# A change to a kernel

A Trainium2 kernel in raw Bass. Each change is traced through the code before it is run; then its result is given, and at the end why.

## The inputs

From the reference program:

~~~python
D_MODEL = 1024
BATCH = 1
SEQ = 256
DEPTH = 1
N_MEM = 256
EPS = 1e-6
MLSTM_HEADS = 4
MLSTM_HEAD_DIM = D_MODEL // MLSTM_HEADS
MLSTM_DIM = MLSTM_HEADS * MLSTM_HEAD_DIM
MLSTM_CHUNK = 128
CONV_WIDTH = 4
SGU_GROUPS = 8
SGU_GROUP_DIM = D_MODEL // SGU_GROUPS
SGU_DIM = SGU_GROUPS * SGU_GROUP_DIM
SGU_CHUNK = 128
N_BRANCH = 2
IN_WIDTHS = (2 * MLSTM_DIM, MLSTM_DIM, MLSTM_DIM, MLSTM_HEADS, MLSTM_HEADS, SGU_DIM, SGU_DIM, N_BRANCH * D_MODEL)
IN_DIM = sum(IN_WIDTHS)
SPLIT_POINTS = tuple(int(s) for s in np.cumsum(IN_WIDTHS)[:-1])
XATTN_HEADS = 4
XATTN_HEAD_DIM = D_MODEL // XATTN_HEADS
XATTN_DIM = XATTN_HEADS * XATTN_HEAD_DIM
MOE_GROUPS = 4
EXPERTS_PER_GROUP = 8
N_EXPERTS = MOE_GROUPS * EXPERTS_PER_GROUP
MOE_TOPK = 2
EXPERT_FF = D_MODEL // 2
MOE_BLOCK = 128
GRID_W = 64
CTX_LEN = 256
D_HYENA = 512
HYENA_ORDER = 2
FILTER_EMB = 33
FILTER_WIDTH = 64
FILTER_TARGET = 1e-2
FAST_DECAY_PCT = 0.3
SLOW_DECAY_PCT = 1.5
N_HEADS = 4
HEAD_DIM = 64
def setup_inputs(seed=0):
    out = dict(first_inputs(seed))
    for name, value in second_inputs(seed + 1).items():
        if name != "x":
            out[name + "_2"] = value
    return out
def setup_inputs(seed=0):
    import zlib
    import numpy as np
    out = dict(_drawn_inputs(seed))
    spreads = {}
    factors = {'norm_mix_g': 3.42,
     'b_gate': 8.0,
     'conv_b': 48.899,
     'mh_norm_g': 4.691,
     'sgu_norm_g': 5.064,
     'b_s': 4.104,
     'norm_x_g': 7.07,
     'norm_mem_g': 8.0,
     'b_rg': 64.0,
     'b_re': 37.744,
     'norm_f_g': 8.532,
     'b_ada_2': 3.325,
     'g_mix_post_2': 34.407,
     'g_ffn_pre_2': 2.725,
     'g_ffn_post_2': 36.074,
     'hy_conv_b_2': 28.69,
     'hy_f_b1_2': 18.183,
     'hy_f_b2_2': 19.125,
     'hy_f_b3_2': 4.639,
     'hy_f_freq_2': 25.343,
     'lambda_q1_2': 3.177,
     'lambda_k1_2': 170.824,
     'att_subln_g_2': 39.624,
     'norm_moe_g': 8.0,
     'w_rg': 3.051,
     'w_re': 3.004,
     'w1': 2.82,
     'g_mix_pre_2': 2.772,
     'hy_f_w1_2': 3.161,
     'hy_f_w2_2': 2.89,
     'hy_f_w3_2': 3.025,
     'lambda_q2_2': 8.0,
     'lambda_k2_2': 64.0}
    for name, (base, spread) in spreads.items():
        noise = np.random.default_rng([zlib.crc32(name.encode()), seed]).standard_normal(out[name].shape)
        drawn = base * np.exp(spread * noise) if base else spread * noise
        out[name] = __import__('jax').numpy.asarray(drawn.astype(out[name].dtype))
    for name, factor in factors.items():
        out[name] = (out[name] * factor).astype(out[name].dtype)
    return out
~~~

## The kernel

This version passes the check below. Parts that the changes do not touch are left out, as marked.

~~~python
from collections import deque
from contextlib import ExitStack
import concourse.bass as bass
from concourse import mybir
ALU = mybir.AluOpType
ACT = mybir.ActivationFunctionType
AX_X = mybir.AxisListType.X
F32 = mybir.dt.float32
F32R = mybir.dt.float32r
I32 = mybir.dt.int32
P = 128
D = 1024
KD = D // P
N = 256
NT = N // P
# ... lines 16 to 25 left out
DHY = 512
DV = 128
DFF = 2816
FC = DFF // P
# ... lines 30 to 81 left out
    before = len(units)
# ... lines 83 to 102 left out
def two_blocks(nc, w, out):
# ... lines 104 to 118 left out
    with ExitStack() as ctx:
        def sb(name, shape, dt=F32):
            return ctx.enter_context(nc.sbuf_tensor(name, shape, dt))
        def sem(name):
            return ctx.enter_context(nc.semaphore(name))
        def both(name, shape):
            with ExitStack() as given_back:
                plain = given_back.enter_context(nc.sbuf_tensor(name, shape, F32))
# ... lines 127 to 129 left out
        arena, arena_parts = both("arena", [P, 16384])
        actT, actT_parts = both("actT", [P, KD, N])
        rows = sb("rows", [P, 4, D])
        ident = sb("ident", [P, P])
        ones = sb("ones", [P, P])
        before = sb("before", [P, P])
# ... lines 136 to 138 left out
        eps = sb("eps", [P, 1])
# ... lines 140 to 143 left out
        stat = sb("stat", [P, 64])
# ... lines 145 to 159 left out
        PS = [ctx.enter_context(nc.psum_tensor(f"bank{b}", [P, 512], F32)) for b in range(8)]
        def at(o, n):
            return arena[:, o:o + n]
        def tiles(o, t, n):
            return arena[:, o:o + t * n].rearrange("p (t n) -> p t n", t=t)
# ... lines 165 to 198 left out
        hatH = tiles(0, NT, D)
# ... lines 200 to 214 left out
        G2 = tiles(12288, NT, 2 * D)
        P12 = actT[:].rearrange("p k n -> p (k n)").rearrange("p (b i n) -> p b i n", b=2, i=2)
        aT = arena[:, 9216:10240].rearrange("p (b j n) -> p b j n", b=2, j=4)
        O = tiles(2048, NT, DHY)
        Oc = tiles(3072, NT, DHY)
        comb2 = tiles(5120, NT, D)
        hat1 = tiles(5120, NT, D)
        mixed = tiles(0, NT, D)
        ffT = tiles(4096, FC, N)
        ffs = tiles(9728, 2, 512)
        def high_place(p):
            return ring_parts[:, p // 4, 1024 * (p % 4):1024 * (p % 4 + 1)]
        def split_tiles(high, low, k=KD):
# ... lines 228 to 231 left out
        ctx_parts = [actT_parts, split_tiles(0, 10240)[1]]
        hT_place = AT[SLOT["hT"]]
        hT_parts = [ring_parts[:, hT_place, o:o + KD * N].rearrange("p (k n) -> p k n", k=KD) for o in (0, KD * N)]
        hT_plain = ring[:, hT_place, KD * N:2 * KD * N].rearrange("p (k n) -> p k n", k=KD)
        zT_parts = split_tiles(0, 1024, 4)
        oT_parts = split_tiles(10240, 11264, 4)
        comb2T_parts = split_tiles(7168, 9216)
        ff_plain = tiles(12288, KD, N)
        ff_parts = split_tiles(2048, 12288)
        def ff_high(f):
            if f < 8:
                return arena_parts[:, f * N:(f + 1) * N]
            if f < 14:
                return arena_parts[:, 10752 + (f - 8) * N:10752 + (f - 7) * N]
            return arena_parts[:, 14336 + (f - 14) * N:14336 + (f - 13) * N]
# ... lines 247 to 252 stand in the diff
        hid1 = work[0:64, 384:640]
        hid65 = work[0:65, 384:640]
        hidt = arena[0:64, 13312:13568]
        def ada_parts(j):
            base = 3072 if j < 4 else 12288 if j < 7 else 9216
            return at(base + 512 * (j % 2), 512)
        bank_full = [sem(f"bank_full{b}") for b in range(8)]
        part_read = sem("part_read")
# ... lines 261 to 266 stand in the diff
        s = {}
        for name in ("E_ready G_ready O_rms On_ready SVn_ready Y_ready Z_ready a_ready choice_ready "
                     "comb2_ready comb_ready consts count_ready gmoe_in ctx_in decay_cols dexp dmax down filt_arg "
# ... lines 270 to 276 stand in the diff
                "sel", "gate", "gathered", "gated", "upped", "turned", "down", "scattered",
                "xg", "gt", "h13", "sil", "hid", "y0", "y1", "low0", "low1", "acc")}
            m["loaded"] = [sem(f"{tag}_loaded{r}") for r in range(R + 1)]
# ... lines 280 to 304 left out
            def did(ins, on=None, hold=True):
                which, value = on if isinstance(on, tuple) else (chain if on is None else on, None)
                ins.then_inc(which, 1)
                if value is None:
                    value = count[id(which)] = count.get(id(which), 0) + 1
                if hold:
                    eng.wait_ge(which, value)
            return did
        JOB = {}
        SPLIT = []
        PART_END = []
        UNIT_END = {}
        def full(eng, name):
            b, n = JOB[name]
            eng.wait_ge(bank_full[b], n + 1)
            return PS[b]
        def emptied(eng, *names):
            for name in names:
                b, n = JOB[name]
                eng.wait_ge(bank_free[b], n + 1)
        def jobs_of(tag, a, b=None, between="_"):
            return [f"{tag}{i}" for i in range(a)] if b is None else [f"{tag}{i}{between}{j}" for i in range(a) for j in range(b)]
        def free(name):
            return bank_free[JOB[name][0]], JOB[name][1] + 1
        @block.tensor
        def _(pe):
            jobs, given, reading, quarters, uses = [0], [], [None], [0], [0] * 8
            high_places = deque(4 * R + q for q in range(4))
            last_in = {place: None for place in high_places}
            def take(name, bank=None):
                b = jobs[0] % 8 if bank is None else bank
                if bank is None:
                    jobs[0] += 1
                n = uses[b]
                JOB[name] = (b, n)
                uses[b] += 1
                if n:
                    pe.wait_ge(bank_free[b], n)
                return PS[b]
            def give(name, mm):
                mm.then_inc(bank_full[JOB[name][0]], 1)
                given.append(JOB[name])
            def unit(name, k, n, part=0):
                i = reading[0] = SLOT[name]
                r = AT[i]
                pe.wait_ge(unit_loaded[r], 16 * PARTS_UP_TO[i])
# ... lines 351 to 382 stand in the diff
                    PART_END.append((bank_full[given[-1][0]], given[-1][1] + 1))
                else:
                    quarters[0] += 1
                    mm.then_inc(part_read, 1)
                    PART_END.append((part_read, quarters[0]))
                if q == 3:
                    UNIT_END[SLOT[name]] = PART_END[-1]
            def split_quarter(name, q, acts, jobs, kn=KD, banks=None):
                if q == 0:
                    for n, (job, _) in enumerate(jobs):
                        take(job, None if banks is None else banks[n])
                quarter_ready(name, q)
                wts = weights(name, q, kn)
                for job, places in jobs:
                    mm = three_terms(PS[JOB[job][0]], places, q, acts, wts, kn)
# ... lines 398 to 405 stand in the diff
            def split_tokens(tag, name, acts):
                split_product(name, acts, token_jobs(tag))
            def split_features(tag, name, acts):
                split_product(name, acts, [(f"{tag}_{c}", [(j * N, N, None, (2 * c + j) * P) for j in range(2)]) for c in range(2)])
            def turn(names, src, hats=None, tiles_of=range(NT)):
                for t in tiles_of:
                    n = 2 * t
                    if hats is not None:
                        pe.wait_ge(s["norm_hat"], hats + t + 1)
                    for g in range(src.shape[2] // 512):
                        ps = take(names[n])
                        for j in range(4):
                            mm = pe.transpose(ps[:, j * P:(j + 1) * P], src[:, t, (4 * g + j) * P:(4 * g + j + 1) * P], ident[:])
                        give(names[n], mm)
                        n += 1
            def token_major(tag, lhs, wts, kn, t_list=(0, 1)):
# ... lines 422 to 439 left out
            def ada_part(j):
# ... lines 441 to 443 left out
                wts = unit(f"ada{j}", KD, 512)
                ps = take(f"adaA{j}")
                for k in range(KD):
                    g = k % 4
                    mm = pe.matmul(ps[32 * g:32 * g + 32, :], scT[:, k, :], wts[:, k, :], start=(k < 4), stop=(k >= 4),
                                   skip_group_check=True)
# ... lines 450 to 462 left out
            pe.wait_ge(act_low, 4)
# ... lines 464 to 531 left out
            for j in range(4):
                if j == 0:
                    pe.wait_ge(act_low, 8)
# ... lines 535 to 557 left out
            pe.wait_ge(act_low, 12)
# ... lines 559 to 652 left out
            pe.wait_ge(s["wroute_in"], 64)
# ... lines 654 to 695 left out
            def up(n, j):
# ... lines 697 to 703 left out
                mm.then_inc(moe["upped"], 1)
# ... lines 705 to 710 left out
            def down(n):
                w2u = [loaded(n, 3 * j + 2).rearrange("p (k n) -> p k n", k=KF) for j in range(2)]
                reach(pe, moe["hid"], 2 * n + 2)
                for half in range(2):
                    reach(pe, moe[f"low{half}"], n)
                    for k in range(KF):
                        for j in range(2):
                            mm = pe.matmul(PS[4 + half][j * C:(j + 1) * C, :], hidT[:, j, k, :],
                                           w2u[j][:, k, half * 512:(half + 1) * 512], start=(k == 0), stop=(k == KF - 1),
                                           skip_group_check=True)
# ... lines 721 to 768 left out
            gather(0, 0)
            gather(0, 1)
            spectrum(6, 6)
# ... lines 772 to 783 stand in the diff
                for i in range(3):
                    ps = take(f"utok{t}{i}")
                    for j in range(4):
                        mm = pe.transpose(ps[:, j * P:(j + 1) * P], uT[:, 4 * i + j, t * P:(t + 1) * P], ident[:])
                    give(f"utok{t}{i}", mm)
            def filler(name, *qs):
                tag = {"p3": "p3", "p5": "p5", "p6": "gg0", "p7": "gg1", "p8": "gg2", "p9": "gg3"}[name]
                for q in qs:
                    split_quarter(name, q, hT_parts, token_jobs(tag), banks=(6, 7))
            def bank(name):
                while jobs[0] % 8 in (6, 7):
                    jobs[0] += 1
                return take(name)
# ... lines 797 to 879 left out
            UNIT_END[SLOT["hT"]] = PART_END[-1]
            for q in range(4):
                place = 4 * hT_place + q
                high_places.append(place)
                last_in[place] = "hT"
            def wide_jobs(tag):
# ... lines 886 to 901 stand in the diff
                for job, places in wide[0:2]:
                    mm = three_terms(PS[JOB[job][0]], places, q, oT_parts, weights("attup", q, 4), 4)
# ... lines 904 to 909 stand in the diff
                        if q == 3:
                            give(job, mm)
                        quarter_read("attup", q, mm, q == 3)
                if job == wide[2][0]:
                    give(job, mm)
                    pe.wait_ge(s["comb2_ready"], 2)
                    turn([f"c2T{i}" for i in range(4)], comb2, tiles_of=(0,))
            def mixed_out(t):
                pe.wait_ge(act_low, 26 + 2 * t)
                for j in range(2):
                    take(f"mo{j}_{t}")
                    for q in range(4):
                        if t == 0:
                            quarter_ready(f"mo{j}", q)
                        mm = three_terms(PS[JOB[f"mo{j}_{t}"][0]], [(0, 512, t, 0)], q, comb2T_parts, weights(f"mo{j}", q, KD), KD)
                        if q == 3:
                            give(f"mo{j}_{t}", mm)
                        if t:
                            quarter_read(f"mo{j}", q, mm, q == 3)
                        if t and j == 1 and q == 1:
                            turn([f"fT{i}" for i in range(4)], hat1, hats=12, tiles_of=(0,))
                    if t == 0 and j == 0:
                        pe.wait_ge(s["comb2_ready"], 4)
# ... lines 933 to 941 stand in the diff
            def down_chunk(f, t, half):
                high, low = weights(f"dn{f // 4}", f % 4, 4)
                for n, (act_f, wts) in enumerate(((ff_high(f), high), (ff_high(f), low), (ff_low(f), high))):
                    mm = pe.matmul(accs[t][half][:], act_f[:, t * P:(t + 1) * P], wts[:, 0, half * 512:(half + 1) * 512],
# ... lines 946 to 952 stand in the diff
                        for half in range(2):
                            mm = down_chunk(f, t, half)
                    quarter_read(f"dn{f // 4}", f % 4, mm)
            for t in range(NT):
                for half in range(2):
                    for f in range(FC - 4, FC):
                        mm = down_chunk(f, t, half)
                    give(f"dn{half}_{t}", mm)
        def quarter(n):
            name, q, place, before_it = SPLIT[n]
            r = AT[SLOT[name]]
            return ring[:, r, 1024 * q:1024 * (q + 1)], ring_parts[:, r, 1024 * q:1024 * (q + 1)], high_place(place)
# ... lines 965 to 968 left out
        def _(dve):
            did = chained(dve, dve_chain)
            inverses, lows, act_lows = [0], [0], [0]
            def split_low(count=4):
                for _ in range(count):
                    n = lows[0]
                    lows[0] += 1
                    if n < len(SPLIT):
                        src, low, high = quarter(n)
                        dve.wait_ge(high_ready, n + 1)
                        dve.tensor_tensor(low, src, high, ALU.subtract).then_inc(low_ready, 1)
            def split_activations(parts, plain=actT, which=range(4)):
                for i in which:
                    act_lows[0] += 1
                    dve.wait_ge(act_high, act_lows[0])
                    dve.tensor_tensor(eighth(i, parts[1]), eighth(i, plain), eighth(i, parts[0]), ALU.subtract).then_inc(act_low, 1)
            def split_banks(names, parts, places):
                for name, place in zip(names, places):
                    ps = full(dve, name)
                    act_lows[0] += 1
                    dve.wait_ge(act_high, act_lows[0])
                    low, high = parts[1][place], parts[0][place]
                    did(dve.tensor_tensor(low, ps[:].rearrange("p (k n) -> p k n", k=4), high, ALU.subtract), free(name))
                    dve.sem_inc(act_low, 1)
# ... lines 993 to 1023 left out
            dve.wait_ge(s["x_in"], 16)
# ... lines 1025 to 1229 left out
            for h in range(H):
                ps = full(dve, f"xs{h}")
                did(dve.tensor_reduce(stat[:, 8:10], ps[:].rearrange("p (t n) -> p t n", t=2), AX_X, ALU.max))
                did(dve.tensor_scalar(stat[:, 10:12], stat[:, 8:10], -(DH ** -0.5), None, ALU.mult), s["xmax"])
                dve.wait_ge(s["xexp"], 2 * (h + 1))
# ... lines 1235 to 1294 left out
            dve.wait_ge(s["wroute_in"], 64)
# ... lines 1296 to 1345 left out
            def xg(n, half):
# ... lines 1347 to 1349 left out
                dve.tensor_tensor(xgT[:, 4 * half:4 * half + 4].rearrange("p k b c -> p k (b c)"),
                                  PS[half][:].rearrange("p (k c) -> p k c", k=KD // 2), g8, ALU.mult).then_inc(moe["xg"], 1)
# ... lines 1352 to 1356 left out
            def low(n, half):
# ... lines 1358 to 1360 left out
                dve.scalar_tensor_tensor(out=yB[1][:, c], in0=PS[4 + half][:], scalar=slot_gate, in1=yB[0][:, c],
                                         op0=ALU.mult, op1=ALU.subtract).then_inc(moe[f"low{half}"], 1)
            def acc(n):
                for half in range(2):
                    for t in range(NT):
# ... lines 1366 to 1368 left out
                        dve.tensor_tensor(xs, xs, PS[6 + t][:], ALU.add).then_inc(moe["acc"], 1)
# ... lines 1370 to 1407 left out
            for t in range(NT):
                inv = inverse_rms()
                did(dve.scalar_tensor_tensor(out=x[:, t, :], in0=x[:, t, :], scalar=inv, in1=rows[:, 0, :],
                                             op0=ALU.mult, op1=ALU.mult), s["x_new"])
# ... lines 1412 to 1422 stand in the diff
                    a = v[:, t, :].rearrange("p (c d) -> p c d", d=64)
                    b = work[:, 0:512].rearrange("p (c d) -> p c d", d=64)
                    a4 = v[:, t, :].rearrange("p (c r h d) -> p (c r) h d", r=2, h=2, d=16)
                    b4 = work[:, 0:512].rearrange("p (c r h d) -> p (c r) h d", r=2, h=2, d=16)
                    for hf in range(2):
                        for r in range(2):
                            sn = rope[:, 1, t, r * 32 + hf * 16:r * 32 + hf * 16 + 16].unsqueeze(1).broadcast_to([P, 8, 16])
                            did(dve.tensor_tensor(b4[:, r::2, hf, :], a4[:, r::2, 1 - hf, :], sn, ALU.mult), hold=(hf == 1 and r == 1))
                    did(dve.tensor_tensor(a, a, rope[:, 0, t, :].unsqueeze(1).broadcast_to([P, 8, 64]), ALU.mult))
                    did(dve.tensor_tensor(a, a, b, ALU.add), s["rope_done"])
            hw = col2("hy_conv_w_2").rearrange("p (w c) -> p w c", w=3)
            hb = col2("hy_conv_b_2")
            def convolve3(j):
                name = f"hy{j // 2}_{j % 2}"
# ... lines 1437 to 1490 left out
            def tile_places(k):
                return [(slice(None), slice(0, 4), slice(t * P, (t + 1) * P)) for t in range(NT)]
# ... lines 1493 to 1510 left out
            def attended(n):
                h, t = divmod(n, NT)
                ps = full(dve, f"do{n}")
                did(dve.tensor_scalar(O[:, t, h * DV:(h + 1) * DV], ps[:, 0:DV], columns(n)[4][:, 0:1], None, ALU.mult), free(f"do{n}"))
# ... lines 1515 to 1522 left out
                if n:
                    attended(n - 1)
# ... lines 1525 to 1531 stand in the diff
            split_low(2)
            dve.wait_ge(s["O_rms"], 2)
            did(dve.reciprocal(stat[:, 48:56], stat[:, 32:40]))
            did(dve.tensor_tensor(stat[:, 48:56], stat[:, 48:56], stat[:, 40:48], ALU.mult))
            for n in range(H * NT):
                h, t = divmod(n, NT)
                o = O[:, t, h * DV:(h + 1) * DV]
# ... lines 1539 to 1545 stand in the diff
                    nm = f"hyo{half}_{t}"
                    ps = full(dve, nm)
                    g = G2[:, t, half * 512:(half + 1) * 512]
                    did(dve.tensor_tensor(g, g, ps[:], ALU.mult), free(nm))
            def combined(t):
                dve.wait_ge(s["G2_ready"], 3 + t)
                for half in range(2):
                    nm = f"atto{half}_{t}"
                    ps = full(dve, nm)
                    g = G2[:, t, D + half * 512:D + (half + 1) * 512]
                    c = comb2[:, t, half * 512:(half + 1) * 512]
                    did(dve.tensor_tensor(g, g, ps[:], ALU.mult), free(nm))
                    did(dve.tensor_tensor(c, g, G2[:, t, half * 512:(half + 1) * 512], ALU.add), s["comb2_ready"])
# ... lines 1559 to 1563 left out
            split_banks(["c2T0", "c2T1"], comb2T_parts, eighths(0))
# ... lines 1565 to 1567 left out
            split_banks(["c2T2", "c2T3"], comb2T_parts, eighths(1))
            split_low(1)
            def post(tag, t, row, dst):
                inv = inverse_rms()
                for half in range(2):
                    name = f"{tag}{half}_{t}"
                    c = slice(half * 512, (half + 1) * 512)
                    did(dve.scalar_tensor_tensor(out=dst[:, t, c], in0=PS[JOB[name][0]][:], scalar=inv, in1=rows[:, row, c],
                                                 op0=ALU.mult, op1=ALU.mult), free(name))
# ... lines 1577 to 1607 stand in the diff
            for t in range(NT):
                post("dn", t, 2, ended)
        @block.scalar
        def _(act):
            did = chained(act, act_chain)
            norms, highs = [0], [0]
            def split_high(count=4):
                for _ in range(count):
                    n = highs[0]
                    highs[0] += 1
                    if n < len(SPLIT):
                        src, low, high = quarter(n)
                        name, q, place, before_it = SPLIT[n]
                        if q == 0:
                            i = SLOT[name]
                            act.wait_ge(unit_loaded[AT[i]], 16 * PARTS_UP_TO[i])
                        if before_it == "hT":
                            act.wait_ge(*UNIT_END[SLOT["hT"]])
                        elif before_it is not None:
                            act.wait_ge(*PART_END[before_it])
                        act.activation(high, src, ACT.Copy).then_inc(high_ready, 1)
            def split_activations(names, parts, plain=actT, which=range(4)):
                for i in which:
                    emptied(act, names[i])
                    act.activation(eighth(i, parts[0]), eighth(i, plain), ACT.Copy).then_inc(act_high, 1)
            def split_banks(names, parts, places):
                for name, place in zip(names, places):
                    ps = full(act, name)
                    act.activation(parts[0][place], ps[:].rearrange("p (k n) -> p k n", k=4), ACT.Copy).then_inc(act_high, 1)
# ... lines 1637 to 1642 left out
            def rms_of_banks(tag, t, junk):
                n = norms[0]
                norms[0] += 1
                sums = stat[:, 2 * t:2 * t + 2]
                for half in range(2):
                    ps = full(act, f"{tag}{half}_{t}")
                    did(act.activation(junk[:, t, half * 512:(half + 1) * 512], ps[:], ACT.Square, accum_out=sums[:, half:half + 1]))
                did(act.activation(msq[:, n, 0:1], sums[:, 0:1], ACT.Identity, bias=sums[:, 1:2]))
                did(act.activation(msq[:, n, 0:1], msq[:, n, 0:1], ACT.Sqrt, scale=1.0 / D, bias=eps[:, 0:1]), s["norm_rms"])
            act.wait_ge(s["consts"], 9)
            act.wait_ge(s["x_in"], 16)
# ... lines 1654 to 1760 left out
            for h in range(H):
                act.wait_ge(s["xmax"], h + 1)
# ... lines 1763 to 1768 left out
                act.sem_inc(free(f"xs{h}")[0], 1)
# ... lines 1770 to 1792 left out
            def gt(n):
# ... lines 1794 to 1797 left out
                act.activation(selT, PS[1][:, 0:N], ACT.Copy).then_inc(moe["gt"], 1)
            def h(n, j):
                reach(act, moe["upped"], 2 * n + j + 1)
                reach(act, moe["turned"], 2 * n)
                act.activation(h13[:, j, :].rearrange("p (k q) -> p k q", k=KF),
                               PS[2][:].rearrange("p (q k) -> p k q", k=KF), ACT.Copy).then_inc(moe["h13"], 1)
# ... lines 1804 to 1834 left out
            split_high(2)
            act.wait_ge(moe["acc"], 4 * PAIRS)
            rms(x, tiles(2048, NT, D))
            split_high(2)
            for t in range(NT):
                act.wait_ge(s["x_new"], t + 1)
# ... lines 1841 to 1847 stand in the diff
                    ps = full(act, name)
                    did(act.activation(dst[:, first + t, :], ps[:], ACT.Copy), free(name), hold=False)
            evicted("p4c", Kall, NT)
            split_high(6)
            evicted("p5c", Vall, NT)
            split_high(4 * 3 + 2)
            evicted("p4", Kall)
            for t in range(NT):
                for i in (1, 2):
                    ps = full(act, f"utok{t}{i}")
                    did(act.activation(UT[:, t, i * 512:(i + 1) * 512], ps[:], ACT.Copy), free(f"utok{t}{i}"), hold=False)
            split_high(6)
            evicted("p3", Q)
            split_high(4)
            evicted("p5", Vall)
            def tile_places(k):
                return [(slice(None), slice(0, 4), slice(t * P, (t + 1) * P)) for t in range(NT)]
# ... lines 1865 to 1874 left out
            def gate_columns(j):
                act.wait_ge(s["Y_ready"], 8)
                for t in range(NT):
                    nm = f"gg{j}_{t}"
                    ps = full(act, nm)
                    did(act.activation(G2[:, t, j * 512:(j + 1) * 512], ps[:], ACT.Copy), free(nm), hold=False)
            gate_columns(0)
            def exponentials(n):
# ... lines 1883 to 1886 left out
                for i in range(2):
                    nm = f"ds{n}{i}"
                    ps = full(act, nm)
                    did(act.activation(P12[:, n % 2, i, :], ps[:], ACT.Exp, scale=0.125, bias=stat[:, o + 2 + i:o + 3 + i],
                                       accum_out=stat[:, o + 4 + i:o + 5 + i]), s["dexp"])
                    act.sem_inc(free(nm)[0], 1)
            exponentials(0)
            for n in range(H * NT):
                if n + 1 < H * NT:
                    exponentials(n + 1)
                split_high(1)
                if n % 4 == 3:
                    gate_columns(1 + n // 4)
                ps = full(act, f"aT{n}")
# ... lines 1901 to 1907 stand in the diff
                o = Oc[:, t, h * DV:(h + 1) * DV]
                did(act.activation(o, o, ACT.Square, scale=OSCALE, accum_out=stat[:, 32 + n:33 + n]), s["O_rms"] if n == 7 else None)
# ... lines 1910 to 1925 stand in the diff
            split_banks(["c2T0", "c2T1"], comb2T_parts, eighths(0))
            split_high()
# ... lines 1928 to 1955 stand in the diff
            for t in range(NT):
                rms_of_banks("dn", t, tiles(12288, NT, D))
        @block.gpsimd
        def _(pool):
            did = chained(pool, pool_chain)
            pool.memset(eps[:], EPS).then_inc(s["consts"], 1)
            pool.memset(ones[:], 1.0).then_inc(s["consts"], 1)
            did(pool.memset(ident[:], 0.0))
# ... lines 1964 to 1966 left out
            pool.affine_select(out=ident[:], in_=ident[:], compare_op=ALU.not_equal, fill=1.0, base=0, pattern=[[-1, P]],
# ... lines 1968 to 1975 left out
            pool.memset(stat[:, :], 0.0).then_inc(s["consts"], 1)
# ... lines 1977 to 2010 left out
            pool.dma_start(wroute[:, :, 0:NG], w["w_rg"][0].rearrange("(p k) n -> p k n", p=P)).then_inc(s["wroute_in"], 16)
            pool.dma_start(wroute[:, :, NG:], w["w_re"][0].rearrange("(p k) n -> p k n", p=P)).then_inc(s["wroute_in"], 16)
            pool.dma_start(rbias[:, 0:NG], w["b_rg"].broadcast_to([P, NG])).then_inc(s["wroute_in"], 16)
            pool.dma_start(rbias[:, NG:], w["b_re"].broadcast_to([P, NE])).then_inc(s["wroute_in"], 16)
# ... lines 2015 to 2039 left out
        def _(sp):
            sp.dma_start(x[:], w["x"][0].rearrange("(t p) n -> p t n", p=P)).then_inc(s["x_in"], 16)
# ... lines 2042 to 2065 left out
            def computed(n):
                def wait(u):
                    if u % 3 == 2:
                        sp.wait_ge(moe["down"], 2 * n + 2)
                    else:
                        sp.wait_ge(moe["upped"], 2 * n + u // 3 + 1)
# ... lines 2072 to 2083 left out
            with sp.If(most > C):
# ... lines 2085 to 2087 left out
                sp.wait_ge(moe["upped"], NE * PASSES)
# ... lines 2089 to 2095 left out
            for t in range(NT):
                for half in range(2):
                    c = slice(half * 512, (half + 1) * 512)
                    sp.wait_ge(s["x_new"], 6 + 2 * t + half + 1)
# ... lines 2100 to 2141 left out
~~~

## The check

Each version is built for the chip and then run in the instruction-level simulator with its race detector on. The run must end, and the outputs must be finite and agree with the reference within bounds. A version can fail by a data race, a semaphore race, a deadlock, NaN or inf, wrong values, a read of memory that it has not written, or a refusal by the build. The simulator fills memory that was never written with NaN and refuses most reads of bytes that still belong to an earlier tile.

## Change 1, to the kernel above

~~~diff
--- before.py
+++ after.py
@@ -247,6 +247,8 @@
         def ff_low(f):
             return arena_parts[:, 4096 + f * N:4096 + (f + 1) * N]
         ended = tiles(2048, NT, D)
+        EARLY = 2
+        hidden_tok = tiles(4096, 2 * EARLY, 256)
         featT = work[0:33, 0:N]
         fw1 = work[0:33, 256:320]
         fw2 = work[0:64, 320:384]
@@ -261,6 +263,7 @@
         high_ready, low_ready = sem("high_ready"), sem("low_ready")
         act_high, act_low = sem("act_high"), sem("act_low")
         hidden_high, hidden_low = sem("hidden_high"), sem("hidden_low")
+        early_high, early_low = sem("early_high"), sem("early_low")
         bank_free = [sem(f"bank_free{b}") for b in range(8)]
         unit_loaded = [sem(f"unit_loaded{r}") for r in range(R + 1)]
         act_chain, dve_chain, pool_chain = sem("act_chain"), sem("dve_chain"), sem("pool_chain")
@@ -270,7 +273,7 @@
                      "filt_in hid_ones fw3_in filt_sin gate_rows hF_ready h_rms if_ready lam_dot lam_exp lam_in mem_in "
                      "misc_in norm_hat norm_rms out_stored p_ready qk_ready order_ready pick_ready G2_ready O_ms O_clamped rope_done rope_in "
                      "route_exp route_in rows1_in rows2_in rows_g rowsh_in rowsp_in sheet1_in sheet2_in silu_c "
-                     "upped wroute_in x_in x_new xexp xmax ").split():
+                     "gut_silu upped wroute_in x_in x_new xexp xmax ").split():
             s[name] = sem(name)
         def moe_sems(tag):
             m = {n: sem(f"{tag}_{n}") for n in (
@@ -351,32 +354,39 @@
                 return ring[:, r, part:part + k * n].rearrange("p (k n) -> p k n", k=k)
             def used(name=None):
                 UNIT_END[reading[0] if name is None else SLOT[name]] = (bank_full[given[-1][0]], given[-1][1] + 1)
-            def quarter_ready(name, q):
+            def quarter_high(name, q):
                 n = len(SPLIT)
                 place = high_places.popleft()
                 high_places.append(place)
                 SPLIT.append((name, q, place, last_in[place]))
                 last_in[place] = n
                 pe.wait_ge(high_ready, n + 1)
-                pe.wait_ge(low_ready, n + 1)
+            def quarter_at(name, q):
+                return max(n for n, entry in enumerate(SPLIT) if entry[:2] == (name, q))
+            def quarter_low(name, q):
+                pe.wait_ge(low_ready, quarter_at(name, q) + 1)
+            def quarter_ready(name, q):
+                quarter_high(name, q)
+                quarter_low(name, q)
             def weights(name, q, kn):
                 n = kn // 4
                 i = SLOT[name]
                 low = ring_parts[:, AT[i], 1024 * q:1024 * (q + 1)].rearrange("p (k n) -> p k n", k=n)
-                at_n = max(m for m, entry in enumerate(SPLIT) if entry[:2] == (name, q))
-                return high_place(SPLIT[at_n][2]).rearrange("p (k n) -> p k n", k=n), low
-            def three_terms(ps, places, q, acts, wts, kn):
+                return high_place(SPLIT[quarter_at(name, q)][2]).rearrange("p (k n) -> p k n", k=n), low
+            TERMS = ((0, 0), (0, 1), (1, 0))
+            HIGH_WEIGHTS, LOW_WEIGHTS = ((0, 0), (1, 0)), ((0, 1),)
+            def three_terms(ps, places, q, acts, wts, kn, terms=TERMS):
                 for o, width, tokens, c0 in places:
                     for k in range(kn // 4):
                         kk = kn // 4 * q + k
-                        for ha, hw in ((0, 0), (0, 1), (1, 0)):
+                        for ha, hw in terms:
                             act_k, w_k = acts[ha][:, kk], wts[hw][:, k]
                             if tokens is None:
                                 pair = w_k[:, c0:c0 + P], act_k
                             else:
                                 pair = act_k[:, tokens * P:(tokens + 1) * P], w_k[:, c0:c0 + width]
                             mm = pe.matmul(ps[:, o:o + width], *pair, start=(o == 0 and kk == 0 and ha + hw == 0),
-                                           stop=(kk == kn - 1 and ha == 1), skip_group_check=True)
+                                           stop=(kk == kn - 1 and (ha, hw) == terms[-1] and terms != HIGH_WEIGHTS), skip_group_check=True)
                 return mm
             def quarter_read(name, q, mm, given_at_end=False):
                 if given_at_end:
@@ -398,8 +408,10 @@
                     if q == 3:
                         give(job, mm)
                 quarter_read(name, q, mm, q == 3)
-            def split_product(name, acts, jobs, kn=KD):
+            def split_product(name, acts, jobs, kn=KD, between=None):
                 for q in range(4):
+                    if between is not None:
+                        between(q)
                     split_quarter(name, q, acts, jobs, kn)
             def token_jobs(tag):
                 return [(f"{tag}_{t}", [(0, 512, t, 0)]) for t in range(NT)]
@@ -772,12 +784,30 @@
             banks_free(*range(6))
             pass_program(pe, settle, step, alone, head_slot={pe.engine: 16})
             pe.wait_ge(act_low, 16)
-            split_tokens("p4c", "p4x", ctx_parts)
-            turn([f"hT{i}" for i in range(4)], hatH, hats=10)
-            split_tokens("p5c", "p5x", ctx_parts)
-            pe.wait_ge(act_low, 20)
+            p4c = token_jobs("p4c")
+            for job, _ in p4c:
+                take(job)
+            for q in range(2):
+                quarter_high("p4x", q)
+                for job, places in p4c:
+                    three_terms(PS[JOB[job][0]], places, q, ctx_parts, weights("p4x", q, KD), KD, HIGH_WEIGHTS)
+            for q in range(2):
+                quarter_low("p4x", q)
+                for job, places in p4c:
+                    mm = three_terms(PS[JOB[job][0]], places, q, ctx_parts, weights("p4x", q, KD), KD, LOW_WEIGHTS)
+                quarter_read("p4x", q, mm)
+            for q in range(2, 4):
+                split_quarter("p4x", q, ctx_parts, p4c)
+            def token_turn(q):
+                if q == 1:
+                    turn([f"hT{i}" for i in range(4)], hatH, hats=10)
+            split_product("p5x", ctx_parts, token_jobs("p5c"), between=token_turn)
+            def half_of_features(q):
+                if q in (0, 2):
+                    pe.wait_ge(act_low, 18 + q)
             for j in range(3):
-                split_features(f"hy{j}", f"p{j}", hT_parts)
+                split_product(f"p{j}", hT_parts, [(f"hy{j}_{c}", [(i * N, N, None, (2 * c + i) * P) for i in range(2)]) for c in range(2)],
+                              between=half_of_features if j == 0 else None)
             split_tokens("p4", "p4", hT_parts)
             emptied(pe, *jobs_of("hy", 3, 2))
             for t in range(NT):
@@ -886,16 +916,20 @@
                 return [(f"{tag}{half}_{t}", [(0, 512, t, 512 * half)]) for t in range(NT) for half in range(2)]
             emptied(pe, "zT0", "zT1")
             pe.wait_ge(act_low, 22)
-            split_product("hyup", zT_parts, wide_jobs("hyo"), 4)
-            pe.wait_ge(s["On_ready"], 8)
-            for t in range(NT):
-                ps = take(f"oT{t}")
-                for j in range(4):
-                    mm = pe.transpose(ps[:, j * P:(j + 1) * P], O[:, t, j * P:(j + 1) * P], ident[:])
-                give(f"oT{t}", mm)
+            def heads_turned(q):
+                if q == 3:
+                    pe.wait_ge(s["On_ready"], 8)
+                    for t in range(NT):
+                        ps = take(f"oT{t}")
+                        for j in range(4):
+                            mm = pe.transpose(ps[:, j * P:(j + 1) * P], O[:, t, j * P:(j + 1) * P], ident[:])
+                        give(f"oT{t}", mm)
+            while jobs[0] % 8:
+                jobs[0] += 1
+            split_product("hyup", zT_parts, wide_jobs("hyo"), 4, between=heads_turned)
             pe.wait_ge(act_low, 24)
             wide = wide_jobs("atto")
-            for job, _ in wide:
+            for job, _ in wide[0:2]:
                 take(job)
             for q in range(4):
                 quarter_ready("attup", q)
@@ -904,6 +938,7 @@
                     if q == 3:
                         give(job, mm)
             for job, places in wide[2:4]:
+                take(job)
                 for q in range(4):
                     mm = three_terms(PS[JOB[job][0]], places, q, oT_parts, weights("attup", q, 4), 4)
                     if job == wide[3][0]:
@@ -933,9 +968,40 @@
                         turn([f"c2T{i}" for i in range(4)], comb2, tiles_of=(1,))
             mixed_out(0)
             mixed_out(1)
+            def first_units(t, q, j, terms):
+                return three_terms(PS[JOB[f"gut{j}_{t}"][0]], [(0, 512, t, 0)], q, ff_parts, weights(f"gu{j}", q, KD), KD, terms)
+            for j in range(EARLY):
+                take(f"gut{j}_0")
+                for q in range(4):
+                    quarter_high(f"gu{j}", q)
+                    if j == 0 and q in (0, 2):
+                        pe.wait_ge(act_low, 29 + q // 2)
+                    first_units(0, q, j, HIGH_WEIGHTS)
             turn([f"fT{i}" for i in range(4)], hat1, hats=12, tiles_of=(1,))
-            pe.wait_ge(act_low, 32)
-            for j in range(FC // 2):
+            for j in range(EARLY):
+                for q in range(4):
+                    quarter_low(f"gu{j}", q)
+                    mm = first_units(0, q, j, LOW_WEIGHTS)
+                give(f"gut{j}_0", mm)
+            for j in range(EARLY):
+                take(f"gut{j}_1")
+                for q in range(4):
+                    if j == 0 and q in (0, 2):
+                        pe.wait_ge(act_low, 31 + q // 2)
+                    mm = first_units(1, q, j, TERMS)
+                    if q == 3:
+                        give(f"gut{j}_1", mm)
+                    quarter_read(f"gu{j}", q, mm, q == 3)
+            def hidden_turned(j):
+                emptied(pe, f"gut{j}_0", f"gut{j}_1")
+                ps = take(f"guT{j}")
+                for c in range(2):
+                    for t in range(NT):
+                        mm = pe.transpose(ps[:, c * N + t * P:c * N + (t + 1) * P], hidden_tok[:, 2 * j + t, c * P:(c + 1) * P], ident[:])
+                give(f"guT{j}", mm)
+            for j in range(EARLY, FC // 2):
+                if EARLY < j <= 2 * EARLY:
+                    hidden_turned(j - EARLY - 1)
                 split_product(f"gu{j}", ff_parts, [(f"{nm}{j}", [(c * N, N, None, 256 * i + c * P) for c in range(2)])
                                                    for i, nm in enumerate(("gate", "up"))])
             accs = [[take(f"dn{half}_{t}") for half in range(2)] for t in range(NT)]
@@ -946,7 +1012,10 @@
                                    start=(f == 0 and n == 0), stop=(f == FC - 1 and n == 2), skip_group_check=True)
                 return mm
             for f in range(FC):
-                pe.wait_ge(hidden_low, f // 2 + 1)
+                if f < 2 * EARLY:
+                    pe.wait_ge(early_low, f // 2 + 1)
+                else:
+                    pe.wait_ge(hidden_low, f // 2 + 1 - EARLY)
                 quarter_ready(f"dn{f // 4}", f % 4)
                 if f < FC - 4:
                     for t in range(NT):
@@ -1412,11 +1481,9 @@
             split_low(2)
             hat(hatH, x)
             split_low(2)
-            for n in range(4):
+            for n, settled in ((0, ()), (2, (0,)), (1, (2,)), (3, (1, 3))):
                 turned_modulated([f"hT{i}" for i in range(4)], hT_plain, 0, 0, 0, (n,))
-                if n:
-                    split_activations(hT_parts, hT_plain, (n - 1,))
-            split_activations(hT_parts, hT_plain, (3,))
+                split_activations(hT_parts, hT_plain, settled)
             split_low(6)
             def rotate(v, tiles_of=range(NT)):
                 for t in tiles_of:
@@ -1525,7 +1592,7 @@
             split_low(1)
             attended(H * NT - 1)
             did(dve.tensor_scalar(Oc, O, 2.0 ** 80, -2.0 ** 80, ALU.min, ALU.max), s["O_clamped"])
-            split_low(4)
+            split_low(3)
             dve.wait_ge(s["O_rms"], 1)
             did(dve.tensor_scalar(stat[:, 40:48], stat[:, 32:40], 2.0 ** 128 * OSCALE ** 2, OSCALE, ALU.is_lt, ALU.mult))
             did(dve.tensor_scalar(stat[:, 32:40], stat[:, 32:40], 1.0 / DV, EPS * OSCALE ** 2, ALU.mult, ALU.add), s["O_ms"])
@@ -1539,7 +1606,7 @@
                 did(dve.scalar_tensor_tensor(out=o, in0=o, scalar=stat[:, 48 + n:49 + n], in1=subg[:], op0=ALU.mult, op1=ALU.mult), s["On_ready"])
             split_low(2)
             split_banks(["oT0", "oT1"], oT_parts, tile_places(4))
-            split_low(2)
+            split_low(3)
             for t in range(NT):
                 dve.wait_ge(s["G2_ready"], t + 1)
                 for half in range(2):
@@ -1577,31 +1644,53 @@
                     did(dve.tensor_tensor(x[:, t, c], x[:, t, c], dst[:, t, c], ALU.add), s["x_new"], hold=False)
             fT = [f"fT{i}" for i in range(4)]
             post("mo", 0, 1, mixed)
+            split_low(1)
             hat(hat1, x, (0,))
-            split_low(2)
+            split_low(1)
             turned_modulated(fT, ff_plain, 2, 16, 0, (0, 1))
             split_activations(ff_parts, ff_plain, (0, 1))
-            split_low(2)
             post("mo", 1, 1, mixed)
+            split_low(1)
             hat(hat1, x, (1,))
+            split_low(1)
             turned_modulated(fT, ff_plain, 2, 16, 0, (2, 3))
             split_activations(ff_parts, ff_plain, (2, 3))
             split_low()
+            def first_hidden(j, t):
+                name = f"gut{j}_{t}"
+                dve.wait_ge(s["gut_silu"], EARLY * t + j + 1)
+                did(dve.tensor_tensor(hidden_tok[:, 2 * j + t, :], ffs[:, t, 256 * j:256 * (j + 1)], PS[JOB[name][0]][:, 256:512], ALU.mult),
+                    free(name), hold=False)
+            for j in range(EARLY):
+                first_hidden(j, 0)
+            split_low()
+            for j in range(EARLY):
+                first_hidden(j, 1)
+                split_low(2)
             dve.wait_ge(s["rowsh_in"], 32)
             did(dve.tensor_tensor(rows[:, 2, :], rows[:, 2, :], rows[:, 3, :], ALU.mult))
             def hidden_lows(j):
-                dve.wait_ge(hidden_high, 2 * (j + 1))
+                dve.wait_ge(hidden_high, 2 * (j + 1 - EARLY))
                 for f in (2 * j, 2 * j + 1):
                     ins = dve.tensor_tensor(ff_low(f), ffT[:, f, :], ff_high(f), ALU.subtract)
                 ins.then_inc(hidden_low, 1)
-            for j in range(FC // 2):
+            def early_lows(j):
+                ps = full(dve, f"guT{j}")
+                dve.wait_ge(early_high, 2 * (j + 1))
+                for c in range(2):
+                    did(dve.tensor_tensor(ff_low(2 * j + c), ps[:, c * N:(c + 1) * N], ff_high(2 * j + c), ALU.subtract),
+                        free(f"guT{j}") if c else None)
+                dve.sem_inc(early_low, 1)
+            for j in range(EARLY, FC // 2):
                 split_low()
                 emptied(dve, f"gate{j}")
                 ps = full(dve, f"up{j}")
                 did(dve.tensor_tensor(ffT[:, 2 * j:2 * j + 2, :], ffs[:, j % 2, :].rearrange("p (c n) -> p c n", c=2),
                                       ps[:].rearrange("p (c n) -> p c n", c=2), ALU.mult), free(f"up{j}"))
-                if j:
+                if j > EARLY:
                     hidden_lows(j - 1)
+                if EARLY < j <= 2 * EARLY:
+                    early_lows(j - EARLY - 1)
             split_low()
             hidden_lows(FC // 2 - 1)
             split_low(FC - 4)
@@ -1841,7 +1930,7 @@
                 rms(x, hatH, (t,))
             split_high(2)
             hT = [f"hT{i}" for i in range(4)]
-            split_activations(hT, hT_parts, hT_plain)
+            split_activations(hT, hT_parts, hT_plain, (0, 2, 1, 3))
             def evicted(tag, dst, first=0):
                 for t in range(NT):
                     name = f"{tag}_{t}"
@@ -1901,7 +1990,7 @@
                 if n >= 2:
                     full(act, f"do{n - 2}")
                 did(act.activation(aT[:, n % 2], ps[:].rearrange("p (k n) -> p k n", k=4), ACT.Copy), free(f"aT{n}"), hold=False)
-            split_high(2)
+            split_high(3)
             act.wait_ge(s["O_clamped"], 1)
             for n in range(H * NT):
                 h, t = divmod(n, NT)
@@ -1910,16 +1999,16 @@
             split_high(2)
             act.wait_ge(s["O_ms"], 1)
             did(act.activation(stat[:, 32:40], stat[:, 32:40], ACT.Sqrt), s["O_rms"])
+            gate_columns(3)
+            split_high(3)
+            split_banks(["oT0", "oT1"], oT_parts, tile_places(4))
             split_high(2)
-            for t in range(NT):
-                g = G2[:, t, 0:D]
-                did(act.activation(g, g, ACT.Sigmoid), s["G2_ready"], hold=False)
-            gate_columns(3)
-            split_high()
-            split_banks(["oT0", "oT1"], oT_parts, tile_places(4))
-            for t in range(NT):
-                g = G2[:, t, D:2 * D]
-                did(act.activation(g, g, ACT.Sigmoid), s["G2_ready"], hold=False)
+            for half in range(2):
+                for t in range(NT):
+                    emptied(act, f"gg{2 * half}_{t}", f"gg{2 * half + 1}_{t}")
+                    g = G2[:, t, half * D:(half + 1) * D]
+                    did(act.activation(g, g, ACT.Sigmoid), s["G2_ready"], hold=False)
+            did(act.activation(stat[:, 58:59], eps[:, 0:1], ACT.Sqrt))
             split_high()
             def eighths(t):
                 return [(slice(None), slice(4 * g, 4 * g + 4), slice(t * P, (t + 1) * P)) for g in range(2)]
@@ -1928,28 +2017,45 @@
             split_banks(["c2T2", "c2T3"], comb2T_parts, eighths(1))
             fT = [f"fT{i}" for i in range(4)]
             rms_of_banks("mo", 0, hat1)
+            split_high(2)
             act.wait_ge(s["x_new"], 4)
             rms(x, hat1, (0,))
+            split_high(4)
+            split_activations(fT, ff_parts, ff_plain, (0, 1))
+            rms_of_banks("mo", 1, hat1)
             split_high(2)
-            split_activations(fT, ff_parts, ff_plain, (0, 1))
-            split_high(2)
-            rms_of_banks("mo", 1, hat1)
             act.wait_ge(s["x_new"], 6)
             rms(x, hat1, (1,))
             split_activations(fT, ff_parts, ff_plain, (2, 3))
+            def first_silu(j, t):
+                ps = full(act, f"gut{j}_{t}")
+                did(act.activation(ffs[:, t, 256 * j:256 * (j + 1)], ps[:, 0:256], ACT.Silu), s["gut_silu"], hold=False)
+            for j in range(EARLY):
+                first_silu(j, 0)
             split_high()
+            for j in range(EARLY):
+                first_silu(j, 1)
+                split_high(2)
             def hidden_highs(j):
                 emptied(act, f"up{j}")
                 for f in (2 * j, 2 * j + 1):
                     act.activation(ff_high(f), ffT[:, f, :], ACT.Copy).then_inc(hidden_high, 1)
-            for j in range(FC // 2):
+            def early_highs(j):
+                ps = full(act, f"guT{j}")
+                for c in range(2):
+                    act.activation(ff_high(2 * j + c), ps[:, c * N:(c + 1) * N], ACT.Copy).then_inc(early_high, 1)
+            for j in range(EARLY, FC // 2):
                 split_high()
                 ps = full(act, f"gate{j}")
-                if j >= 2:
+                if j < 2 * EARLY:
+                    emptied(act, *[f"gut{i}_{j - EARLY}" for i in range(EARLY)])
+                else:
                     emptied(act, f"up{j - 2}")
                 did(act.activation(ffs[:, j % 2, :], ps[:], ACT.Silu), free(f"gate{j}"))
-                if j:
+                if j > EARLY:
                     hidden_highs(j - 1)
+                if EARLY < j <= 2 * EARLY:
+                    early_highs(j - EARLY - 1)
             split_high()
             hidden_highs(FC // 2 - 1)
             split_high(FC - 4)
~~~

### Trace

1. Hunks in order.
- `hidden_tok` at arena 4096..5120; semaphores `early_high`, `early_low`, `gut_silu`.
- `quarter_ready` split into high and low waits; `three_terms` gains `terms`.
- `between` hook; p4x/p5x/hT turn reordered; hT waits 18 and 20.
- hyup starts at bank 0, with oT turned before its q 3; atto takes become late.
- gu0, gu1 become token-major (`gut`), then `guT`; the down wait is split.
- DVE: hT order, split counts, `first_hidden`, `early_lows`.
- ACT: same order, counts, G2 sigmoids grouped, a Sqrt into stat column 58, `first_silu`, `early_highs`.

2. Do the term subsets keep the accumulation whole? HIGH is (0,0),(1,0); LOW is (0,1). `start` needs o=0, kk=0, ha+hw=0, so it fires once, in the high pass. LOW adds afterwards without start. The Trainium skill's PSUM page says a matmul without `first_mm` adds where the bit is set; each bank holds one job here. All three products occur once. Closed.

3. Does `PART_END[n]` still match split n? p4x highs are q0,q1 and reads are q0,q1, then q2,q3. gu0 and gu1 take highs q0..3 each, and reads in the t=1 phase follow that same order. At q=3 `give(gut{j}_1)` precedes `quarter_read`, so `given[-1]` is right. The p4x early reads are not q 3 and use `part_read`. Matched.

4. How many high places do gu0 and gu1 need? Eight quarters are live together. There are four original places plus four from hT, eight in all. gu0 takes mo0's, gu1 takes mo1's, gu2 takes gu0's. It fits exactly, so ACT must not be asked for a gu2 high before t=1 reads gu0.

5. Position of ACT's splits. After the eight-trip attention loop the old code did 2+2+2+4, then 4+4 before `rms_of_banks("mo", 0)`: 18. The new code does 3+2+3+2+4+4 = 18. Old mo1_0 needed every mo quarter by then, so at most two quarters before hyup remain after the loop (2+4+4+8 = 18). Taking exactly two, gu0 q0 is next. New: 2, then 4, then 2, eight in all, gu0 and gu1 complete before the second `split_activations`. That activation needs fT2, fT3, which PE turns only after all eight highs. The fit is exact. A larger lead would ask for gu2 too early; earlier split counts are partly in omitted lines. The printed lines put no contradiction there.

6. Subsequent ACT work: `first_silu(j,0)` needs gu0, gu1 lows. DVE does 1+1+1+1+4 = 8 lows before `first_hidden`, covering them. ACT's next four highs, gu2, wait for gu0 reads. PE reaches those after act_low 31 and 32, both already supplied. Then 2+2 gives gu3 against gu1 reads, with gut1_1 available. New sum 16 for ACT (2+4+2+4+2+2) and 16 for DVE (1+1+1+1+4+4+2+2); old was 2+2+4 plus two loop trips of four, also 16. No cycle.

7. Do half-waits cover their operands? For hT, order 0,2,1,3 makes act_low 18 mean eighths 0 and 2, both tokens for kk 0..3; q0,q1 read those. At q2 the wait is 20. DVE's settled tuples are (), 0, 2, 1+3, the same order. For ff, 29/30 cover token tile 0 and 31/32 tile 1, matching t. Closed.

8. hT turning now follows p5x q0, needing five ready quarters. ACT prints 2+2+2 before its hT activations. DVE prints 2+2 plus omitted splits; four alone would stall p5x q0. Later ACT counts 6 and DVE 6 run in parallel, which favours equal totals of six, but the deciding lines are left out.

9. Banks from hyup: hyo 0..3, oT 4,5, atto0_0/1_0 6,7, atto0_1 0, c2T0/1 1,2, atto1_1 3, mo0_0 4, c2T2/3 5,6, mo1_0 7, mo0_1 0, mo1_1 1, fT0/1 2,3, gut0_0/1_0 4,5, fT2/3 6,7, gut0_1/1_1 0,1, gate2/up2 2,3, guT0 4, gate3/up3 5,6, guT1 7. Does atto0_1 wait on something behind it? It needs hyo0_0 freed, which DVE does before `combined`, after `G2_ready` 1 from ACT sigmoids that need no attup product. gut0_1 needs mo0_1 freed by `post("mo", 1)`. Every prior user drains without the new one.

10. oT before hyup q3: PE needs On_ready 8 and three hyup quarters. DVE lows before oT are 1+3+2+2 = 8, against old 9 for four quarters; one fewer quarter is required, so the margin is unchanged. ACT has eight highs. DVE's eight lows include q3, before hyo is read. `gate_columns(3)` follows five highs, enough for the remaining p9 quarters. G2_ready values 1,2 mean hyena gates t=0,1 and 3,4 attention gates, as consumed.

11. Memory of `hidden_tok`: tiles 2j+t lie where ff_low(2j), ff_low(2j+1) go. `early_lows(j)` waits for guTj full, so the transposes have read them. Main ffT starts at f=4, address 5120, over hat1, whose turns preceded gut completion. ffs 9728..10752 overlaps comb2T low, whose last reader, mixed_out(1), precedes gut0_0 on PE; TensorE matmuls complete in order by the skill.

12. ffs reuse: j=2 overwrites row 0 after gut0_0, gut1_0 are emptied; j=3 row 1 after gut0_1, gut1_1. Then up2 for j=4. DVE reads ffs after `gut_silu` EARLY*t+j+1: 1,2,3,4, in ACT order. Both bank readers are finished when DVE frees.

13. Layout: gate columns 0..255, up 256..511, as the old 256*i + c*P. Transposed column c*N+t*P gives feature c, token tile t. `ff_high`/`ff_low(2j+c)` agree. Early sems: DVE waits early_high 2 and 4, PE waits early_low 1,1,2,2. hidden_low for f=4 is 1, last f=21 is 9; nine loop units supply it. GpSimd is not involved; operands are legal.

14. Sqrt into stat[:, 58:59] reads the written `eps`. Apart from this Sqrt and GpSimd's memset of the whole of stat, printed uses of stat stop at 55; `columns(n)` is left out. No conflict shows.

15. Weighed: nothing printed yields a fault. The riskiest access is the gu highs filling all eight places; `PART_END` waits and the 2+4+2 count close it. Residual risk is a stall from omitted split counts. The forecast is a pass.

Verdict before the run: it passes the check (chance of passing: 77 in 100).

### Result

The version passed the check. It also gave the right result on a Trainium2 chip.

## Why change 1 passed

A near version failed with a data race:

~~~text
RaceCondition: Single-core race (core 0)
READ(arena) without proper synchronization with prior op WRITE(arena) which is Activation instruction #469, but this READ is only synchronized with Activation instructions through #468.
Prior Instruction I-8980 : ACT Activation wait:S[bank_full6]>=29 out=[dt.float32@arena_set+13824:[[16384, 128], [1, 512]]] in=[dt.float32@bank6_set:[[512, 128], [1, 512]], 0, 1, 0] func=ActivationFunctionType.Copy  update:S[bank_free6]++1
Current Instruction I-9000 : ACT Activation out=[dt.float32@arena_set+13312:[[16384, 128], [1, 1024]]] in=[dt.float32@arena_set+13312:[[16384, 128], [1, 1024]], 0, 1, 0] func=ActivationFunctionType.Sigmoid  update:S[G2_ready]++1
~~~

From that version to this one:

~~~diff
--- before.py
+++ after.py
@@ -2006,4 +2006,5 @@
             for half in range(2):
                 for t in range(NT):
+                    emptied(act, f"gg{2 * half}_{t}", f"gg{2 * half + 1}_{t}")
                     g = G2[:, t, half * D:(half + 1) * D]
                     did(act.activation(g, g, ACT.Sigmoid), s["G2_ready"], hold=False)
~~~

The place most easily broken is the second half of the grouped sigmoids. `gate_columns(3)` copies gg3 into G2 with `hold=False`, and the Sigmoid on `G2[:, t, D:2D]` reads those columns on the same engine.

The near version lacks `emptied(act, f"gg{2 * half}_{t}", ...)`. Its message gives a write at arena 13824 = 12288 + 3*512 (gg3_0, from bank6) and a read of 1024 columns from 13312 = 12288 + 1024. The read was covered only through Activation #468; the write is #469.

`split_banks(["oT0", "oT1"], ...)` stands between them but does not help for bank 6. After `while jobs[0] % 8`, hyo takes banks 0 to 3 and oT 4 and 5, so PE retakes 6 only for atto0_0. The oT fulls therefore carry no wait on `bank_free6`.

In the kernel before, the same sigmoid also followed oT. Likely its unaligned rotation had already retaken banks 6 and 7; the starting bank is not printed.

`emptied` waits for the value each Copy's own increment gives. The deciding rule, that queue order on ACT is not completion, comes from the message. The VectorE page measures stale same-engine reads too, for a ScalarE accumulator output used as the next `scale`.

The trace in hindsight. The outcome was right, but the trace never tested the access that most needed a wait. Step 10 follows "G2_ready values 1,2" to their consumers and does not ask whether the unheld gg3 copies finish before the Sigmoid; step 1 says "G2 sigmoids grouped" and omits the added `emptied`. Step 9 had the key fact, oT on 4 and 5 and bank 6 first retaken by atto0_0, and did not apply it. Step 15 names the eight high places as riskiest instead. Step 5 guessed "exactly two"; steps 8 and 14 rested on left-out lines (the DVE splits, `columns(n)`). The pass settles the stall doubts of steps 5 and 8 for this version; it shows no fault from stat column 58.

To carry over. When bank assignment or PE job order moves in a semaphore-ordered kernel, recheck each unheld ACT write that a later ACT instruction reads: a wait that once came through a bank being retaken may be gone.
